# A change to a kernel

A Trainium2 kernel in Tile. Each change is traced through the code before it is run; then its result is given, and at the end why.

## The inputs

From the reference program:

~~~python
D_MODEL = 1024
BATCH = 1
SEQ = 512
DEPTH = 2
DEC_BATCH = 1
DEC_SEQ = 256
PAST_LEN = 128
GRID_W = 64
HEAD_DIM = 64
MIX_WIDTH = D_MODEL
Q_BLOCK = 128
NORM_EPS = 1e-6
A_HEADS = 4
A_KV_HEADS = 2
A_THETA = 10000.0
B_HEADS = 4
B_SUB = HEAD_DIM // 2
B_ROT = B_SUB // 4
PARTIAL_THETA = 500000.0
C_HEADS = 4
RET_THETA = 10000.0
RET_CHUNK = 128
D_HEADS = 4
W_LORA = 64
A_LORA = 64
G_LORA = 128
WKV_GN_EPS = 64e-5
D_FF = ((-(-8 * D_MODEL // 3) + 255) // 256) * 256
A_W = A_HEADS * HEAD_DIM
A_KV_W = A_KV_HEADS * HEAD_DIM
B_W = B_HEADS * HEAD_DIM
C_W = C_HEADS * HEAD_DIM
D_W = D_HEADS * HEAD_DIM
A_COLS = A_W + 2 * A_KV_W
B_COLS = 3 * B_W
C_COLS = 4 * C_W
D_SPLITS = (D_W, D_W, D_W, W_LORA, W_LORA, A_LORA, G_LORA)
D_COLS = 3 * D_W + 2 * W_LORA + A_LORA + G_LORA
IN_COLS = A_COLS + B_COLS + C_COLS + D_COLS
GROUP_OFFS = (A_COLS, A_COLS + B_COLS, A_COLS + B_COLS + C_COLS)
kernel_name = 'hybrid_bidir_parallel_heads_encoder'
_first_inputs = setup_inputs
~~~

The reference program's inputs, by name, type and shape:

~~~text
x_prompt: float32 [1, 512, 1024]
x_sample: float32 [1, 256, 1024]
norm_mix_pre: float32 [2, 1024]
norm_mix_post: float32 [2, 1024]
norm_ffn_pre: float32 [2, 1024]
norm_ffn_post: float32 [2, 1024]
w_in: float32 [2, 1024, 3392]
w_out: float32 [2, 1024, 1024]
a_q_gain: float32 [2, 64]
a_k_gain: float32 [2, 64]
b_lambda: float32 [2, 4, 32]
b_subln_gain: float32 [2, 64]
c_gn_gain: float32 [2, 256]
d_mu_prev: float32 [2, 1088]
d_mu_next: float32 [2, 1088]
d_w0: float32 [2, 2, 256]
d_w_up: float32 [2, 2, 64, 256]
d_a0: float32 [2, 256]
d_a_up: float32 [2, 64, 256]
d_g_up: float32 [2, 128, 256]
d_k_k: float32 [2, 256]
d_k_a: float32 [2, 256]
d_r_k: float32 [2, 4, 64]
d_gn_w: float32 [2, 256]
d_gn_b: float32 [2, 256]
ffn_w_gate: float32 [2, 1024, 2816]
ffn_w_up: float32 [2, 1024, 2816]
ffn_w_down: float32 [2, 2816, 1024]
~~~

## The kernel

This version passes the check below. Parts that the changes do not touch are left out, as marked.

~~~python
import math
from contextlib import ExitStack
import numpy as np
import concourse.bass as bass
import concourse.tile as tile
from concourse import mybir
from concourse._compat import with_exitstack
F32 = mybir.dt.float32
F32R = mybir.dt.float32r
BF16 = mybir.dt.bfloat16
AF = mybir.ActivationFunctionType
ALU = mybir.AluOpType
AX = mybir.AxisListType
PSUM = bass.MemoryType.PSUM
DRAM = bass.MemoryType.DRAM
P = 128
L = 2
DM = 1024
NK = DM // P
DFF = 2816
NF = DFF // P
TOK = 768
NT = TOK // P
SEQS = ((0, 512, 0, 4, 0, 8), (512, 256, 4, 2, 8, 4))
NCH = TOK // 64
EPS = 1e-6
GN_EPS = 64e-5
PIECE_D, PIECE_A, PIECE_C, PIECE_V, PIECE_B = 0, 9, 13, 21, 23
PIECE_OUT = 27
PIECE_OUTB = PIECE_OUT + 8
PIECE_FF = PIECE_OUTB + 3
NPIECE = PIECE_FF + 3 * NF
OUT_KS = (4, 5, 6, 7, 0, 1)
DEC = math.exp(-0.5) / 2
FFG = 2
PV_MP, PV_MN, PV_W0, PV_A0, PV_KK, PV_KA, PV_RK, NPV = 0, 9, 18, 22, 24, 26, 28, 30
BC_G, BC_AG, BC_BG, BC_CG, BC_LAM, NBC = 0, 4096, 4288, 4352, 4608, 4736
C_ID, C_MASK, C_BO, C_RA, C_RC, C_RB, C_STR, NC_ = 0, 128, 384, 386, 770, 1154, 1202, 1330
SLOTS = dict(raw=2, whi=3, wlo=3, E0=1, E1=1, E2=1, E3=1, E4=1, D=10, T=3, X=4, Z=3, V=2, Q=3, R=3, sm=2)
TC = dict(schedule_with_timeline_sim=True)
D_RATE, DENSE_RATE = 0.5, 1.5
FAST = (PIECE_D, PIECE_D + 2, PIECE_D + 6)
BANKS = dict(pa=2, pb=2, pS=2, pT=1, pO=1)
def rev(ap, n_dim):
    dims = [list(d) for d in ap.ap]
    st, n = dims[n_dim]
    dims[n_dim] = [-st, n]
    return bass.AP(ap.tensor, ap.offset + st * (n - 1), dims)
class Trunk:
    def __init__(self, ctx, tc, xp, xs, wp, pv, bc, par, cst, scan, strips, yp, ys):
# ... lines 51 to 55 left out
        self.G = ctx.enter_context(tc.tile_pool(name="glob", bufs=1))
        self.ps = ctx.enter_context(tc.tile_pool(name="ps", bufs=1, space=PSUM))
        self.dr = ctx.enter_context(tc.tile_pool(name="dr", bufs=1, space=DRAM))
        G = self.G
        self.cs = G.tile([P, NC_], F32, name="cs")
# ... lines 61 to 65 left out
        self.mhalf = G.tile([P, 1], F32, name="mhalf")
        nc.gpsimd.memset(self.mhalf, -0.5)
        self.hh = G.tile([P, NK, TOK], F32R, name="hh")
        self.hl = G.tile([P, NK, TOK], F32R, name="hl")
        self.nlo = 0
    def slot(self, tag, shape, name, dt=F32):
        return self.G.tile(shape, dt, name=name, tag=tag, bufs=SLOTS[tag])
    def tmp(self, name):
        return self.slot("D", [P, TOK], name)
    def tiny(self, tag, n, name, bufs=2):
        return self.G.tile([P, n], F32, name=name, tag=tag, bufs=bufs)
    def bank(self, tag, name):
        return self.ps.tile([P, 512], F32, name=name, tag=tag, bufs=BANKS[tag])
    def weave(self, streams):
        done = self.done = set()
        st = [[t, scale, gen, None] for t, scale, gen in streams]
        now = 0.0
        while st:
            ready = [x for x in st if x[3] is None or x[3] in done]
            assert ready, [x[3] for x in st]
            x = min(ready, key=lambda x: x[0])
            if x[3] is not None:
                x[3], x[0] = None, max(x[0], now)
            now = max(now, x[0])
            try:
                r = next(x[2])
            except StopIteration:
                st.remove(x)
                continue
            if isinstance(r, (int, float)):
                x[0] += r * x[1]
            elif r not in done:
                x[3] = r
    def xin(self, l, t):
        if l == 0:
            return self.xp[0, t * P:(t + 1) * P, :] if t < 4 else self.xs[0, (t - 4) * P:(t - 3) * P, :]
        return self.xd[t]
    def rsqrt(self, src, n, scale, eps, name, tag):
        nc = self.nc
        r = self.tiny(tag, n, name, 4)
        nc.vector.tensor_scalar(out=r, in0=src, scalar1=scale, scalar2=eps, op0=ALU.mult, op1=ALU.add)
        nc.gpsimd.tensor_tensor(out=r, in0=r, in1=self.mhalf.to_broadcast([P, n]), op=ALU.pow)
        return r
    def piece(self, l, idx, n=1024, tags=("whi", "wlo")):
        nc = self.nc
        raw = self.slot("raw", [P, 1024], f"raw{l}_{idx}")
        nc.sync.dma_start(out=raw[:, :n], in_=self.wp[l, idx][:, :n])
        w = 768 if tags[0] == "D" else 1024
        hi = self.slot(tags[0], [P, w], f"whi{l}_{idx}", F32R)
        lo = self.slot(tags[1], [P, w], f"wlo{l}_{idx}", F32R)
        nc.scalar.activation(hi[:, :n], raw[:, :n], AF.Copy)
        self.nlo += 1
        eng = nc.vector if idx in FAST or self.nlo % 2 == 0 else nc.gpsimd
        eng.tensor_tensor(out=lo[:, :n], in0=raw[:, :n], in1=hi[:, :n].bitcast(F32), op=ALU.subtract)
        return hi, lo
    def tok_mm(self, ps, t, parts, ncol):
        mm = self.nc.tensor.matmul
        tot = sum(len(p[2]) for p in parts) * 3
        i = 0
        for hi, lo, ks, stride, off in parts:
            for kk, k in enumerate(ks):
                c = kk * stride + off
                ah, al = self.hh[:, k, t * P:(t + 1) * P], self.hl[:, k, t * P:(t + 1) * P]
                for a, b in ((ah, hi), (ah, lo), (al, hi)):
                    mm(ps, lhsT=a, rhs=b[:, c:c + ncol], start=i == 0, stop=i == tot - 1)
                    i += 1
    def feat_mm(self, ps, hi, lo, m, tok0, n):
        mm = self.nc.tensor.matmul
        i = 0
        for k in range(NK):
            wh, wl = hi[:, k * m:(k + 1) * m], lo[:, k * m:(k + 1) * m]
            hh, hl = self.hh[:, k, tok0:tok0 + n], self.hl[:, k, tok0:tok0 + n]
            for a, b in ((wh, hh), (wh, hl), (wl, hh)):
                mm(ps, lhsT=a, rhs=b, start=i == 0, stop=i == 3 * NK - 1)
                i += 1
    def split_T(self, src, t, half):
        nc = self.nc
        pt = self.bank(("pT", "pO")[half], f"hT{t}_{half}")
        for k in range(4):
            nc.tensor.transpose(pt[:, k * P:(k + 1) * P], src[:, k * P:(k + 1) * P], self.ident)
        pv = pt.rearrange("p (k c) -> p k c", k=4)
        hi = self.hh[:, half * 4:half * 4 + 4, t * P:(t + 1) * P]
        lo = self.hl[:, half * 4:half * 4 + 4, t * P:(t + 1) * P]
        nc.scalar.activation(hi, pv, AF.Copy)
        nc.vector.tensor_tensor(out=lo, in0=pv, in1=hi.bitcast(F32), op=ALU.subtract)
    def norm_scale(self, src, name):
        ss = self.tiny("ss", 1, name, 4)
        self.nc.scalar.activation(self.junk, src, AF.Square, accum_out=ss)
        return self.rsqrt(ss, 1, 1.0 / DM, EPS, name + "r", "sr")
    def pre_norm(self, x, t, gain):
        r = self.norm_scale(x, f"p{t}")
        for half in range(2):
            c = slice(half * 512, half * 512 + 512)
            xn = self.slot("R", [P, 512], f"xn{t}_{half}")
            self.nc.vector.scalar_tensor_tensor(out=xn, in0=x[:, c], scalar=r, in1=gain[:, c], op0=ALU.mult, op1=ALU.mult)
            self.split_T(xn, t, half)
    def post_norm(self, y, x, t, gain, apart):
        nc = self.nc
        r = self.norm_scale(y, f"q{t}")
        for i in range(2):
            c = slice(512 * i, 512 * i + 512)
            g = self.slot("D", [P, 512], f"yg{t}_{i}") if apart else y[:, c]
            nc.gpsimd.tensor_tensor(out=g, in0=y[:, c], in1=gain[:, c], op=ALU.mult)
            nc.vector.scalar_tensor_tensor(out=x[:, c], in0=g, scalar=r, in1=x[:, c], op0=ALU.mult, op1=ALU.add)
    def gains(self, l, *which):
        self.junk = self.slot("T", [P, DM], f"junk{l}_{which[0]}")
        return [self.gain(l + i // 4, i % 4) for i in which]
    def gain(self, l, i):
        g = self.slot("T", [P, DM], f"gain{l}_{i}")
        self.nc.sync.dma_start(out=g, in_=self.bc[l:l + 1, BC_G + i * DM:BC_G + (i + 1) * DM].to_broadcast([P, DM]))
        return g
    def d_tile(self, l, i, tag, m=P):
        u = self.slot(tag, [P, TOK], f"u{l}_{i}")
        w = self.piece(l, PIECE_D + i, NK * m)
        for s in range(2):
            self.d_part(l, i, u, w, s, m)
        return u
    def d_part(self, l, i, u, w, s, m=P, ps=None, mm=True):
        nc = self.nc
        hi, lo = w
# ... lines 186 to 195 left out
    def pcol(self, base, i):
        return self.pvt[:, base + i:base + i + 1]
    def lora_tanh(self, lhsT, rhs, bias, name, tag="D"):
        nc = self.nc
        o = self.slot(tag, [P, TOK], name)
        for s, (t0, n, *_r) in enumerate(SEQS):
            ps = self.bank("pb", f"{name}_{s}")
            nc.tensor.matmul(ps[:, :n], lhsT=lhsT, rhs=rhs[:, t0:t0 + n], start=True, stop=True)
            nc.scalar.activation(o[:, t0:t0 + n], ps[:, :n], AF.Tanh, bias=bias, scale=0.5)
        return o
    def d_params(self, l):
# ... lines 207 to 224 left out
        self.td = self.dr.tile([12, P, 2, 2, 64], F32, name=f"td{l}")
        self.kd = self.dr.tile([2, 12, P, 2, 4, 64], F32, name=f"kd{l}")
        self.vd = self.dr.tile([TOK, 256], F32, name=f"vd{l}")
        self.yd = self.dr.tile([12, P, 4, 64], F32, name=f"yd{l}")
        self.gd = self.dr.tile([3, P, 512], F32, name=f"gd{l}")
    def d_pair(self, l, p, thwd, ad, uk, r, nts):
        nc = self.nc
        V, S, A, T = nc.vector, nc.scalar, nc.gpsimd, nc.tensor
# ... lines 233 to 241 left out
        V.tensor_scalar(out=rn, in0=rn, scalar1=1e12, scalar2=None, op0=ALU.min)
# ... lines 243 to 254 left out
        V.tensor_scalar(out=kh, in0=ta, scalar1=self.hv[:, 6 + p:7 + p], scalar2=self.hv[:, 8 + p:9 + p], op0=ALU.mult, op1=ALU.add)
        V.tensor_tensor(out=kh, in0=kh, in1=uk, op=ALU.mult)
        V.tensor_scalar(out=ta, in0=ta, scalar1=-0.5, scalar2=-0.5, op0=ALU.mult, op1=ALU.add)
# ... lines 258 to 308 left out
        pb = self.tmp(f"pb{l}_{p}")
        V.scalar_tensor_tensor(out=pb, in0=r, scalar=self.pcol(PV_RK, p), in1=kh, op0=ALU.mult, op1=ALU.mult)
# ... lines 311 to 316 left out
    def d_value(self, l, p):
        nc, S, T = self.nc, self.nc.scalar, self.nc.tensor
        uv = self.d_tile(l, 4 + p, "T")
        for s, (t0, n, tt0, ntl, *_r) in enumerate(SEQS):
            pt = self.bank("pa", f"vt{l}_{p}_{s}")
            for t in range(ntl):
                T.transpose(pt[:, t * P:(t + 1) * P], uv[:, t0 + t * P:t0 + (t + 1) * P], self.ident)
            vs = self.slot("R", [P, 512], f"vs{l}_{p}_{s}")
            S.activation(vs[:, :n], pt[:, :n], AF.Copy)
            nc.sync.dma_start(out=self.vd[t0:t0 + n, p * P:(p + 1) * P].rearrange("(t q) c -> q t c", q=P),
                              in_=vs[:, :n].rearrange("p (t c) -> p t c", c=P))
    def d_gate(self, l):
        nc = self.nc
        V, S, T = nc.vector, nc.scalar, nc.tensor
        H = (slice(0, 64), slice(64, 128))
        sg = self.d_tile(l, 8, "T")
        S.activation(sg, sg, AF.Tanh, scale=0.5)
        V.tensor_scalar(out=sg, in0=sg, scalar1=0.5, scalar2=0.5, op0=ALU.mult, op1=ALU.add)
        gup = self.lor[:, 512:768].rearrange("p (q h x) -> p q h x", q=2, h=2)
        for u in range(3):
            pg = self.bank("pa", f"g{l}_{u}")
            pgv = pg.rearrange("p (c q x) -> p c q x", c=4, q=2)
            for c in range(4):
                e = (4 * u + c) * 64
                for h in range(2):
                    T.matmul(pgv[H[1 - h], c], lhsT=sg[:, e:e + 64], rhs=gup[:, :, h, :], start=True, stop=True)
            g = self.slot("R", [P, 512], f"gs{l}_{u}")
            S.activation(g, pg, AF.Copy)
            nc.sync.dma_start(out=self.gd[u], in_=g)
    def d_inverse(self, l, p, nt):
        nc = self.nc
        V, S, A, T = nc.vector, nc.scalar, nc.gpsimd, nc.tensor
        nb = self.dr.tile([P, 2, 12, 64], F32, name=f"nb{l}_{p}")
        zb = self.dr.tile([96, 32, 32], F32, name=f"zb{l}_{p}")
        f = self.tmp(f"ntf{l}_{p}")
        V.transpose(out=f, in_=nt[0].rearrange("p c x -> p (c x)"))
# ... lines 353 to 375 left out
        zt = self.tmp(f"zt{l}_{p}")
        V.transpose(out=zt, in_=z)
# ... lines 378 to 408 left out
    def d_chain(self, l):
        nc = self.nc
        V, S, A, T = nc.vector, nc.scalar, nc.gpsimd, nc.tensor
        H = (slice(0, 64), slice(64, 128))
        units = [(h, d, q) for h in range(2) for d in range(2) for q in range(2)]
# ... lines 414 to 519 left out
    def d_final(self, l):
        nc = self.nc
        V, S, A, T = nc.vector, nc.scalar, nc.gpsimd, nc.tensor
        H = (slice(0, 64), slice(64, 128))
        for u in (2, 0, 1):
            s = 0 if u < 2 else 1
            _t, _n, _tt, _nt, c0, nch = SEQS[s]
            cb = 4 * u
            j0 = cb - c0
            v = self.tmp(f"fv{l}_{u}")
            vv = v[:, 0:512].rearrange("p (c q x) -> p c q x", c=4, q=2)
            for h in range(2):
                for q in range(2):
                    nc.sync.dma_start(out=vv[H[1 - h], :, q], in_=self.vd[cb * 64:cb * 64 + 256, (2 * q + h) * 64:(2 * q + h) * 64 + 64]
                                      .rearrange("(c t) x -> t c x", t=64))
            g = self.tmp(f"fg{l}_{u}")
            nc.sync.dma_start(out=g[:, 0:512], in_=self.gd[u])
            y, yb = self.tmp(f"y{l}_{u}"), self.tmp(f"yb{l}_{u}")
            yv = y[:, 0:512].rearrange("p (c q x) -> p c q x", c=4, q=2)
            y3 = y[:, 0:512].rearrange("p (c x) -> p c x", x=64)
            j1 = c0 + nch - 4 - j0
            bw = yb[:, 0:512].rearrange("p (c q x) -> p c q x", c=4, q=2)
            nc.sync.dma_start(out=yv, in_=self.yd[cb:cb + 4, :, 0:2].rearrange("c p q x -> p c q x"))
            nc.sync.dma_start(out=bw, in_=self.yd[j1:j1 + 4, :, 2:4].rearrange("c p q x -> p c q x"))
            A.tensor_tensor(out=vv, in0=vv, in1=self.bon[:, cb:cb + 4].unsqueeze(3).to_broadcast([P, 4, 2, 64]), op=ALU.mult)
            V.tensor_tensor(out=yv, in0=yv, in1=rev(bw, 1), op=ALU.add)
            st = self.tiny("fm", 8, f"fm{l}_{u}", 4)
            V.tensor_reduce(out=st, in_=y3, axis=AX.X, op=ALU.add)
            V.tensor_scalar(out=st, in0=st, scalar1=1.0 / 64, scalar2=None, op0=ALU.mult)
            V.tensor_tensor(out=y3, in0=y3, in1=st.unsqueeze(2).to_broadcast([P, 8, 64]), op=ALU.subtract)
            sq = yb
            S.activation(sq[:, 0:512], y[:, 0:512], AF.Square)
            vs = self.tiny("fm", 8, f"fv{l}_{u}", 4)
            V.tensor_reduce(out=vs, in_=sq[:, 0:512].rearrange("p (c x) -> p c x", x=64), axis=AX.X, op=ALU.add)
            r = self.rsqrt(vs, 8, 1.0 / 64, GN_EPS, f"fr{l}_{u}", "fr")
            V.tensor_tensor(out=y3, in0=y3, in1=r.unsqueeze(2).to_broadcast([P, 8, 64]), op=ALU.mult)
            gw = self.gnt[:, 0:128].rearrange("p (a q x) -> p a q x", a=1, q=2).to_broadcast([P, 4, 2, 64])
            gb = self.gnt[:, 128:256].rearrange("p (a q x) -> p a q x", a=1, q=2).to_broadcast([P, 4, 2, 64])
            V.tensor_tensor(out=yv, in0=yv, in1=gw, op=ALU.mult)
            V.tensor_tensor(out=yv, in0=yv, in1=gb, op=ALU.add)
            V.tensor_tensor(out=yv, in0=yv, in1=vv, op=ALU.add)
            V.tensor_tensor(out=y[:, 0:512], in0=y[:, 0:512], in1=g[:, 0:512], op=ALU.mult)
            for h in range(2):
                for q in range(2):
                    col = 768 + (2 * q + h) * 64
                    nc.sync.dma_start(out=self.od[cb * 64:cb * 64 + 256, col:col + 64].rearrange("(c t) x -> t c x", t=64),
                                      in_=yv[H[1 - h], :, q])
            yield 6
    def group_d(self, l):
        S = self.nc.scalar
        self.d_params(l)
        first = [(i, self.slot(tag, [P, TOK], f"u{l}_{i}"), self.piece(l, PIECE_D + i)) for i, tag in ((2, "X"), (6, "V"), (0, "X"))]
        bk = [[self.bank(tag, f"dz{l}_{i}_{s}") for (i, _u, _w), tag in zip(first, tags)]
              for s, tags in ((1, ("pb", "pb", "pS")), (0, ("pa", "pa", "pS")))]
        for s, c in ((1, 0), (0, 0), (0, 256)):
            for (i, u, w), ps in zip(first, bk[1 - s]):
                self.feat_mm(ps[:, c:c + 256], *w, P, SEQS[s][0] + c, 256)
                if s or c:
                    self.d_part(l, i, u, w, s, ps=ps, mm=False)
                yield 2
        (_i, k0, _w), (_i, wd, _w), (_i, r0, _w) = first
        S.activation(wd, wd, AF.Tanh)
        uk, r = [k0], [r0]
        ad = self.d_tile(l, 7, "T", 64)
        yield 3
        nt = [[self.slot("E2", [P, 12, 64], f"nt{l}_0"), self.slot("E3", [P, 12, 64], f"nt{l}_1")],
              [self.slot("E4", [P, 12, 64], f"nt{l}_2"), None]]
        g0 = self.d_pair(l, 0, wd, ad, uk[0], r[0], nt[0])
        yield next(g0)
        uk.append(self.d_tile(l, 3, "X"))
        yield next(g0)
        r.append(self.d_tile(l, 1, "X"))
        self.done.add(("d", l))
        for c in g0:
            yield c
        i0 = self.d_inverse(l, 0, nt[0])
        yield next(i0)
        nt[1][1] = self.tmp(f"nt{l}_3").rearrange("p (c x) -> p c x", x=64)
        g1 = self.d_pair(l, 1, wd, ad, uk[1], r[1], nt[1])
        for c in g1:
            yield c
            c = next(i0, None)
            if c is not None:
                yield c
        for c in i0:
            yield c
        for c in self.d_inverse(l, 1, nt[1]):
            yield c
        for c in self.d_chain(l):
            yield c
        for c in self.d_final(l):
            yield c
        self.done.add(("od", l))
    def small(self, n, name):
        return self.slot("sm", [P, 256], name)[:, :n]
    def rope(self, x, b, ct, st, out=None):
        nc = self.nc
        _p, nt, nh, d = x.shape
        w = d // 2
        H = [slice(0, w), slice(w, d)]
        for h in range(2):
            nc.vector.tensor_tensor(out=b[:, :, :, H[h]], in0=x[:, :, :, H[1 - h]], in1=st.unsqueeze(2).to_broadcast([P, nt, nh, w]), op=ALU.mult)
        out = x if out is None else out
        nc.vector.tensor_tensor(out=out, in0=x, in1=ct.unsqueeze(2).to_broadcast([P, nt, nh, d]), op=ALU.mult)
        for h, op in enumerate((ALU.subtract, ALU.add)):
            nc.gpsimd.tensor_tensor(out=out[:, :, :, H[h]], in0=out[:, :, :, H[h]], in1=b[:, :, :, H[h]], op=op)
    def table(self, base, nt, w):
        c, s = self.cs[:, base:base + nt * w], self.cs[:, base + 4 * w:base + 4 * w + nt * w // 2]
        return c.rearrange("p (t w) -> p t w", w=w), s.rearrange("p (t w) -> p t w", w=w // 2)
    def softmax_rows(self, ps, T, name, out, sums):
        nc = self.nc
        mx = self.tiny("mx", 1, name + "m", 6)
        nc.vector.tensor_reduce(out=mx, in_=ps[:, :T], axis=AX.X, op=ALU.max, negate=True)
        nc.scalar.activation(out, ps[:, :T], AF.Exp, bias=mx, accum_out=sums)
    def skewed(self, n, first, second, third):
        a, b = {}, {}
        for u in range(n + 2):
            if u < n:
                a[u] = first(u)
                yield 1.5
            if u >= 2:
                third(u - 2, b.pop(u - 2))
            if 1 <= u <= n:
                b[u - 1] = second(u - 1, a.pop(u - 1))
            yield 1.5
    def prob_T(self, pr, nt, nm):
        nc = self.nc
        pt = self.bank("pT", f"pt{nm}")
        for j in range(nt):
            nc.tensor.transpose(pt[:, j * P:(j + 1) * P], pr[:, j * P:(j + 1) * P], self.ident)
        o = self.slot("R", [P, 512], f"pT{nm}")
        nc.scalar.activation(o[:, :nt * P], pt[:, :nt * P], AF.Copy)
        return o
    def pv_mm(self, po, pT, v, nt):
        for j in range(nt):
            self.nc.tensor.matmul(po, lhsT=pT[:, j * P:(j + 1) * P], rhs=v[:, j], start=j == 0, stop=j == nt - 1)
    def pieces(self, l, idx):
        return [(*self.piece(l, idx + i), range(4 * i, 4 * i + 4), 256, 0) for i in range(2)]
    def in_proj(self, nm, tt0, nt, parts, copies, i0=0):
        for i in range(nt):
            ps = self.bank("pa", f"z{nm}_{i}")
            self.tok_mm(ps[:, 0:256], tt0 + i, parts, 256)
            for dst, a, b, sc in copies:
                self.nc.scalar.activation(dst[:, i0 + i, a:b], ps[:, a:b], AF.Copy, scale=sc)
            yield 2.6
    def prep_a(self, l, g, s):
        nc = self.nc
        t0, T, tt0, nt, *_r = SEQS[s]
        nm = f"a{l}_{g}_{s}"
        z = self.z[nm]
# ... lines 670 to 684 left out
        qT, kT = self.slot("X", [P, 2, 512], "q" + nm, F32R), self.slot("X", [P, 2, 512], "k" + nm, F32R)
        pt = self.bank("pT", "tq" + nm)
# ... lines 687 to 694 left out
        pt = self.bank("pT", "tk" + nm)
# ... lines 696 to 699 left out
        self.qk[nm] = qT, kT
        yield 2
    def att_a(self, l, g, s):
        nc = self.nc
        t0, T, tt0, nt, *_r = SEQS[s]
        nm = f"a{l}_{g}_{s}"
        z, (qT, kT) = self.z.pop(nm), self.qk.pop(nm)
        po = self.bank("pO", "o" + nm)
        sums = self.tiny("sums", 16, "sum" + nm)[:, :2 * nt]
        def first(i):
            pr = self.slot("Q", [P, 2, 512], f"p{nm}_{i}")
            for h in range(2):
                ps = self.bank("pS", f"s{nm}_{i}_{h}")
                for k in range(2):
                    nc.tensor.matmul(ps[:, :T], lhsT=qT[:, h, i * P:(i + 1) * P], rhs=kT[:, k, :T], start=k == 0, stop=k == 1)
                self.softmax_rows(ps, T, f"x{nm}_{i}_{h}", pr[:, h, :T], sums[:, 2 * i + h:2 * i + h + 1])
            return pr
        def second(i, pr):
            return [self.prob_T(pr[:, h], nt, f"{nm}_{i}_{h}") for h in range(2)]
        def third(i, pT):
            for h in range(2):
                c = (2 * i + h) * 64
                self.pv_mm(po[:, c:c + 64], pT[h], z[:, :, 192:256], nt)
# ... lines 723 to 730 left out
        yield 1
    def prep_c(self, l, g, s):
        nc = self.nc
        t0, T, tt0, nt, *_r = SEQS[s]
        nm = f"c{l}_{g}_{s}"
# ... lines 736 to 746 left out
        yield 2
        qT, kT = self.slot("X", [P, 512], "q" + nm, F32R), self.slot("X", [P, 2, 512], "k" + nm, F32R)
        lo = slice(64, 128)
        pt = self.bank("pT", "tq" + nm)
        for i in range(nt):
            nc.tensor.transpose(pt[:, i * P:(i + 1) * P], xf[:, i, 0:2].rearrange("p a d -> p (a d)"), self.ident)
        nc.scalar.activation(qT[:, :T], pt[:, :T], AF.Copy)
        nc.vector.tensor_tensor(out=qT[lo, :T], in0=pt[lo, :T], in1=qT[lo, :T].bitcast(F32), op=ALU.subtract)
        yield 2
        pt = self.bank("pT", "tk" + nm)
        for i in range(nt):
            nc.tensor.transpose(pt[:, i * P:(i + 1) * P], xf[:, i, 2:4].rearrange("p a d -> p (a d)"), self.ident)
        nc.scalar.activation(kT[:, 0, :T], pt[:, :T], AF.Copy, scale=0.125)
        nc.vector.scalar_tensor_tensor(out=kT[:, 1, :T], in0=pt[:, :T], scalar=0.125, in1=kT[:, 0, :T].bitcast(F32),
                                       op0=ALU.mult, op1=ALU.subtract)
        self.qk[nm] = qT, kT
        yield 2
    def att_c(self, l, g, s):
        nc = self.nc
        t0, T, tt0, nt, *_r = SEQS[s]
        nm = f"c{l}_{g}_{s}"
        z, (qT, kT), strip = self.z.pop(nm), self.qk.pop(nm), self.strip[g]
        w = []
        for j in range(nt):
# ... lines 771 to 773 left out
            for k in range(2):
                nc.tensor.matmul(ps[:, :T], lhsT=kT[:, k, j * P:(j + 1) * P], rhs=qT[:, :T], start=k == 0, stop=k == 1)
            nc.vector.tensor_tensor(out=wt[:, j % 2, :T], in0=ps[:, :T], in1=strip[:, 384 - P * j:384 - P * j + T], op=ALU.mult)
            w.append(wt[:, j % 2])
            yield 1.5
# ... lines 779 to 786 left out
        nc.scalar.activation(sq[:, :nt * 64], po[:, :nt * 64], AF.Square)
        ss = self.tiny("as", 8, f"ss{nm}")[:, :nt]
        nc.vector.tensor_reduce(out=ss, in_=sq[:, :nt * 64].rearrange("p (i d) -> p i d", d=64), axis=AX.X, op=ALU.add)
        r = self.rsqrt(ss, nt, 1.0 / 64, EPS, f"r{nm}", "ar")
        o = self.small(256, f"o{nm}")[:, :nt * 64].rearrange("p (i d) -> p i d", d=64)
        nc.vector.tensor_tensor(out=o, in0=pov, in1=r.unsqueeze(2).to_broadcast([P, nt, 64]), op=ALU.mult)
        nc.vector.tensor_tensor(out=o, in0=o, in1=z[:, :nt, 192:256], op=ALU.mult)
        nc.sync.dma_start(out=self.od[t0:t0 + T, 512 + g * 64:512 + (g + 1) * 64].rearrange("(i q) d -> q i d", q=P), in_=o)
        yield 1
    def zb(self, g, s):
        return self.z[f"b{g}_0"] if s == 0 else self.z["b_1"][:, 2 * g:2 * g + 2]
    def prep_b(self, l, g, s):
        nc = self.nc
        t0, T, tt0, nt, *_r = SEQS[s]
        zt = self.zb(g, s)[:, :nt]
        x = zt.rearrange("p t (h d) -> p t h d", h=8)
        b = self.small(256, f"b{l}_{g}_{s}")[:, :nt * 64].rearrange("p (t h d) -> p t h d", t=nt, h=8)
        self.rope(x[:, :, :, 0:8], b, *self.table(C_RB, nt, 8))
        yield 2
        bd = self.dr.tile([2, P, 4, T], F32, name=f"bd{l}_{g}_{s}")
        for a in range(2):
            pt = self.bank("pb", f"tb{l}_{g}_{s}_{a}")
            for i in range(nt):
                nc.tensor.transpose(pt[:, i * P:(i + 1) * P], zt[:, i, a * P:(a + 1) * P], self.ident)
            hi, lo = [self.slot("R", [P, 512], f"s{n}{l}_{g}_{s}_{a}", F32R)[:, :T] for n in "hl"]
            nc.scalar.activation(hi, pt[:, :T], AF.Copy)
            nc.vector.tensor_tensor(out=lo, in0=pt[:, :T], in1=hi.bitcast(F32), op=ALU.subtract)
            for e, src in enumerate((hi, lo)):
                dst = bd[a, :, e:4:2] if a == 0 else bd[a, :, 2 * e:2 * e + 2]
                nc.sync.dma_start(out=dst, in_=src.bitcast(F32).unsqueeze(1).to_broadcast([P, 2, T]))
            yield 2
        for h in range(2):
            nm = f"b{l}_{g}_{s}_{h}"
            j = (4 if s else 0) + 2 * g + h
            yield ("attb", l, j - 2)
            if s == 0:
                qT, kT = self.slot("X", [P, 2, 512], "q" + nm, F32R), self.slot("X", [P, 2, 512], "k" + nm, F32R)
            else:
                f = self.slot("X", [P, 4, 256], "qk" + nm, F32R)
                qT, kT = f[:, 0:2], f[:, 2:4]
            for a, dst in enumerate((qT, kT)):
                nc.sync.dma_start(out=dst.bitcast(F32), in_=bd[a, 64 * h:64 * h + 64].rearrange("(c d) e t -> (d e) c t", c=2))
            self.qk[nm] = qT, kT
            self.done.add(("prepb", l, j))
            yield 0.5
    def att_b(self, l, g, s, h):
        nc = self.nc
        t0, T, tt0, nt, *_r = SEQS[s]
        nm = f"b{l}_{g}_{s}_{h}"
        qT, kT = self.qk.pop(nm)
        po = self.bank("pO", "o" + nm)
        sums = self.tiny("sums", 16, "sum" + nm)
        vb = self.vb[s]
        def first(i):
            pr = self.slot("Q", [P, 2, 512], f"p{nm}_{i}")
            for c in range(2):
                ps = self.bank("pS", f"s{nm}_{i}_{c}")
                nc.tensor.matmul(ps[:, :T], lhsT=qT[:, c, i * P:(i + 1) * P], rhs=kT[:, c, :T], start=True, stop=True)
                self.softmax_rows(ps, T, f"x{nm}_{i}_{c}", pr[:, c, :T], sums[:, 8 * c + i:8 * c + i + 1])
            r = self.tiny("mx", 1, f"rr{nm}_{i}", 6)
            nc.vector.reciprocal(r, sums[:, 8 + i:9 + i])
            nc.vector.scalar_tensor_tensor(out=r, in0=r, scalar=self.nlam, in1=sums[:, i:i + 1], op0=ALU.mult, op1=ALU.mult)
            nc.vector.scalar_tensor_tensor(out=pr[:, 0, :T], in0=pr[:, 1, :T], scalar=r, in1=pr[:, 0, :T], op0=ALU.mult, op1=ALU.add)
            return pr
        def second(i, pr):
            return self.prob_T(pr[:, 0], nt, f"{nm}_{i}")
        def third(i, pT):
            c = (2 * g + h) * 64
            self.pv_mm(po[:, i * 64:i * 64 + 64], pT, vb[:, :, c:c + 64], nt)
        for c in self.skewed(nt, first, second, third):
            yield c
        nc.vector.reciprocal(sums[:, :nt], sums[:, :nt])
        if h == 0:
            self.ob = self.slot("Z", [P, 4, 2, 64], f"ob{nm}")
        o3 = self.ob[:, :nt, h]
        sq = self.small(256, "sq" + nm)[:, :nt * 64]
        nc.vector.tensor_tensor(out=o3, in0=po[:, :nt * 64].rearrange("p (u d) -> p u d", d=64),
                                in1=sums[:, :nt].unsqueeze(2).to_broadcast([P, nt, 64]), op=ALU.mult)
        nc.scalar.activation(sq.rearrange("p (u d) -> p u d", d=64), o3, AF.Square)
        ss = self.tiny("as", 8, "ss" + nm)[:, :nt]
        nc.vector.tensor_reduce(out=ss, in_=sq.rearrange("p (u d) -> p u d", d=64), axis=AX.X, op=ALU.add)
        r = self.rsqrt(ss, nt, 1.0 / 64, EPS, "r" + nm, "ar")
        nc.vector.tensor_tensor(out=o3, in0=o3, in1=r.unsqueeze(2).to_broadcast([P, nt, 64]), op=ALU.mult)
        nc.gpsimd.tensor_tensor(out=o3, in0=o3, in1=self.bg.unsqueeze(1).to_broadcast([P, nt, 64]), op=ALU.mult)
        yield 2
        if h == 1:
            self.split_o(2 + g, [self.ob[:, i].rearrange("p h d -> p (h d)") for i in range(nt)], t0, f"b{l}_{g}_{s}")
            yield 1
    def split_o(self, k, tiles, t0, name):
        nc = self.nc
        n = len(tiles) * P
        pt = self.bank("pb", f"oT{name}")
        for t, o in enumerate(tiles):
            nc.tensor.transpose(pt[:, t * P:(t + 1) * P], o, self.ident)
        hi = self.hh[:, k, t0:t0 + n]
        nc.scalar.activation(hi, pt[:, :n], AF.Copy)
        nc.vector.tensor_tensor(out=self.hl[:, k, t0:t0 + n], in0=pt[:, :n], in1=hi.bitcast(F32), op=ALU.subtract)
    def att_params(self, l):
        nc = self.nc
        ab = self.tiny("ab", 512, f"ab{l}", 1)
        nc.sync.dma_start(out=ab, in_=self.bc[l:l + 1, BC_AG:BC_LAM].to_broadcast([P, 512]))
        self.ag = ab[:, 0:192]
        self.bg = ab[:, BC_BG - BC_AG:BC_BG - BC_AG + 64]
        cg = ab[:, BC_CG - BC_AG:BC_CG - BC_AG + 256]
        lam_init = 0.8 - 0.6 * math.exp(-0.3 * l)
        lt = self.small(256, f"lam{l}")
        nc.sync.dma_start(out=lt[:, 0:128], in_=self.bc[l:l + 1, BC_LAM:NBC].to_broadcast([P, 128]))
        lp = lt[:, 0:128].rearrange("p (a d) -> p a d", a=4)
        lv = lt[:, 128:192].rearrange("p (a d) -> p a d", a=2)
        nc.vector.tensor_tensor(out=lv, in0=lp[:, 0:4:2], in1=lp[:, 1:4:2], op=ALU.mult)
        le = self.tiny("le", 2, f"le{l}")
        nc.vector.tensor_reduce(out=le, in_=lv, axis=AX.X, op=ALU.add)
        nc.scalar.activation(le, le, AF.Exp)
        self.nlam = self.tiny("nlam", 1, f"nlam{l}")
        nc.vector.tensor_tensor(out=self.nlam, in0=le[:, 1:2], in1=le[:, 0:1], op=ALU.subtract)
        nc.vector.tensor_scalar(out=self.nlam, in0=self.nlam, scalar1=-lam_init, scalar2=None, op0=ALU.add)
        nc.vector.tensor_scalar(out=self.bg, in0=self.bg, scalar1=1.0 - lam_init, scalar2=None, op0=ALU.mult)
        nc.vector.tensor_scalar(out=cg, in0=cg, scalar1=0.5, scalar2=None, op0=ALU.mult)
        self.cg = cg.rearrange("p (h d) -> p h d", h=4)
    def units(self):
        return [("c", g, s) for g in range(4) for s in range(2)] + [("a", g, s) for g in range(2) for s in range(2)]
    def dense(self, l):
        nc = self.nc
        yield ("d", l)
        for p in range(2):
            self.d_value(l, p)
            yield 8
        self.d_gate(l)
        yield 10
        for i, (kind, g, s) in enumerate(self.units()):
            yield ("att", l, i - 3)
            if s == 0:
                w = self.pieces(l, (PIECE_C if kind == "c" else PIECE_A) + 2 * g)
                if kind == "c":
                    self.strip[g] = self.slot("V", [P, 896], f"strip{l}_{g}")
                    nc.sync.dma_start(out=self.strip[g], in_=self.strips[g])
            t0, T, tt0, nt, *_r = SEQS[s]
            nm = f"{kind}{l}_{g}_{s}"
            z = self.z[nm] = self.slot("Z", [P, 4, 256], "z" + nm)
            for c in self.in_proj(nm, tt0, nt, w, [(z, 0, 256, 1.0)]):
                yield c
            self.done.add(("z", l, i))
        n = len(self.units())
        w = self.pieces(l, PIECE_V)
        yield ("att", l, 7)
        for s, (t0, T, tt0, nt, *_r) in enumerate(SEQS):
            v = self.vb[s] = self.slot("V", [P, nt, 256], f"vb{l}_{s}")
            for c in self.in_proj(f"v{l}_{s}", tt0, nt, w, [(v, 0, 256, 1.0)]):
                yield c
        for g in range(2):
            w = self.pieces(l, PIECE_B + 2 * g)
            for s, (t0, T, tt0, nt, *_r) in enumerate(SEQS):
                if s == 0:
                    yield ("att", l, n - 3 + 2 * g)
                    z, i0 = self.slot("Z", [P, 4, 256], f"zb{l}_{g}"), 0
                    self.z[f"b{g}_0"] = z
                else:
                    if g == 0:
                        yield ("att", l, n - 2)
                        self.z["b_1"] = self.slot("Z", [P, 4, 256], f"zb{l}_s")
                    z, i0 = self.z["b_1"], 2 * g
                for c in self.in_proj(f"b{l}_{g}_{s}", tt0, nt, w, [(z, 0, P, 32 ** -0.5), (z, P, 256, 1.0)], i0):
                    yield c
                self.done.add(("zb", l, g, s))
        yield ("att", l, n - 1)
        yield ("od", l)
        for k in OUT_KS:
            o = self.slot("T", [P, NT, P], f"ol{l}_{k}")
            nc.sync.dma_start(out=o, in_=self.od[:, k * P:(k + 1) * P].rearrange("(t q) c -> q t c", q=P))
            for t0, m in ((0, 4), (4, 2)):
                self.split_o(k, [o[:, t0 + t] for t in range(m)], t0 * P, f"{l}_{k}_{t0}")
            yield 1.5
        self.y = [self.slot(f"E{t}" if t < 5 else "V", [P, DM], f"y{l}_{t}") for t in range(NT)]
        for c in range(4):
            for x in self.out_first(l, 0, c):
                yield x
        self.done.add(("out", l))
    def out_first(self, l, s, c):
        w = [(*self.piece(l, PIECE_OUT + 2 * c + i, 768), OUT_KS[3 * i:3 * i + 3], 256, 0) for i in range(2)]
        for t in range(SEQS[s][2], SEQS[s][2] + SEQS[s][3]):
            ps = self.bank("pa", f"op{l}_{c}_{t}")
            self.tok_mm(ps[:, 0:256], t, w, 256)
            self.nc.scalar.activation(self.y[t][:, c * 256:(c + 1) * 256], ps[:, 0:256], AF.Copy)
            yield 2
    def prep(self, l):
        for i, (kind, g, s) in enumerate(self.units()):
            yield ("z", l, i)
            yield ("att", l, i - 2)
            for c in (self.prep_c if kind == "c" else self.prep_a)(l, g, s):
                yield c
            self.done.add(("prep", l, i))
        for s in range(2):
            for g in range(2):
                yield ("zb", l, g, s)
                for c in self.prep_b(l, g, s):
                    yield c
    def att(self, l):
        n = len(self.units())
        self.done |= {("att", l, i) for i in range(-3, 0)}
        for i, (kind, g, s) in enumerate(self.units()):
            yield ("prep", l, i)
            for c in (self.att_c if kind == "c" else self.att_a)(l, g, s):
                yield c
            self.done.add(("att", l, i))
            if i >= n - 2:
                self.done.add(("attb", l, i - n))
        for s in range(2):
            for g in range(2):
                for h in range(2):
                    j = 4 * s + 2 * g + h
                    yield ("prepb", l, j)
                    for c in self.att_b(l, g, s, h):
                        yield c
                    self.done.add(("attb", l, j))
            self.done.add(("o", l, s))
    def out(self, l):
        nc = self.nc
# ... lines 1004 to 1006 left out
        self.x1 = [self.dr.tile([P, DM], F32, name=f"x1{l}_{t}") for t in range(NT)]
        for s, (t0, T, tt0, nt, *_r) in enumerate(SEQS):
            yield ("o", l, s)
            late = None
            for t in range(tt0, tt0 + nt):
                x = self.slot("Z", [P, DM], f"xm{l}_{t}")
                nc.sync.dma_start(out=x, in_=self.xin(l, t))
# ... lines 1014 to 1022 left out
                if late:
                    self.pre_norm(*late, g_pre)
                late = x, t
                yield 3
                if s == 0:
                    for c in self.out_first(l, 1, t):
                        yield c
            self.pre_norm(*late, g_pre)
    def mixers(self, l):
        self.z, self.qk, self.strip, self.vb = {}, {}, {}, [None, None]
        self.od = self.dr.tile([TOK, DM], F32, name=f"od{l}")
        self.att_params(l)
        self.weave([(0, D_RATE, self.group_d(l)), (50, DENSE_RATE, self.dense(l)), (50, 1.0, self.prep(l)), (50, 1.0, self.att(l)),
                    (50, 1.0, self.out(l))])
    def ffn_up(self, l, f, seqs, wg, wu, th, ah, al):
        nc = self.nc
        for s in seqs:
            t0, n, *_r = SEQS[s]
            c = slice(t0, t0 + n)
            pg = self.bank("pS" if len(seqs) < 2 else "pb", f"fg{l}_{f}_{s}")
            self.feat_mm(pg[:, :n], *wg, P, t0, n)
            nc.scalar.activation(th[:, c], pg[:, :n], AF.Tanh, scale=0.5)
            nc.vector.scalar_tensor_tensor(out=th[:, c], in0=th[:, c], scalar=1.0, in1=pg[:, :n], op0=ALU.add, op1=ALU.mult)
        for s in seqs:
            t0, n, *_r = SEQS[s]
            c = slice(t0, t0 + n)
            pu = self.bank("pS", f"fu{l}_{f}_{s}")
            self.feat_mm(pu[:, :n], *wu, P, t0, n)
            nc.vector.scalar_tensor_tensor(out=th[:, c], in0=th[:, c], scalar=0.5, in1=pu[:, :n], op0=ALU.mult, op1=ALU.mult)
        c = slice(SEQS[seqs[0]][0], SEQS[seqs[-1]][0] + SEQS[seqs[-1]][1])
        nc.scalar.activation(ah[:, c], th[:, c], AF.Copy)
        nc.vector.tensor_tensor(out=al[:, c], in0=th[:, c], in1=ah[:, c].bitcast(F32), op=ALU.subtract)
    def ffn_down(self, l, f0, t, act, wd):
        nc = self.nc
        for n in range(2):
            ps = self.bank("pa", f"dn{l}_{f0}_{t}_{n}")
            i, tot = 0, 3 * len(act)
            for (ah, al), (wh, wl) in zip(act, wd):
                a = ah[:, t * P:(t + 1) * P], al[:, t * P:(t + 1) * P]
# ... lines 1062 to 1070 left out
    def ffn(self, l):
        nc = self.nc
        last = l + 1 == L
        if not last:
            self.xd = [self.dr.tile([P, DM], F32, name=f"xd{l}_{t}") for t in range(NT)]
        for f0 in range(0, NF, FFG):
# ... lines 1077 to 1080 left out
            order = ((1,), (0,)) if fin else ((0,), (1,)) if f0 == 0 else ((0, 1),)
            ws = wd = None
            for seqs in order:
                if ws is None:
                    ws = []
                    for j, f in enumerate(range(f0, f0 + FFG)):
                        ws.append([self.piece(l, PIECE_FF + 3 * f + i, tags=("Q", "Q") if len(order) > 1 and j and i else ("whi", "wlo")) for i in range(2)])
                        self.ffn_up(l, f, seqs, *ws[j], *tiles[j])
                    wd = [self.piece(l, PIECE_FF + 3 * f + 2, tags=("X", "X")) for f in range(f0, f0 + FFG)]
                    if fin:
                        g_post, g_next = (*self.gains(l, 3), None) if last else self.gains(l, 3, 4)
                else:
                    for j, f in enumerate(range(f0, f0 + FFG)):
# ... lines 1094 to 1111 left out
    def run(self):
        nc = self.nc
        g, = self.gains(0, 0)
        for t in (4, 5, 0, 1, 2, 3):
            x = self.slot("Z", [P, DM], f"x0_{t}")
            nc.sync.dma_start(out=x, in_=self.xin(0, t))
            self.pre_norm(x, t, g)
        for l in range(L):
            self.mixers(l)
            self.ffn(l)
@with_exitstack
def hybrid_trunk_kernel(ctx: ExitStack, tc: tile.TileContext, *args):
    Trunk(ctx, tc, *args).run()
AX_ORDER = np.arange(64).reshape(2, 2, 16).transpose(1, 0, 2).reshape(64)
# ... lines 1126 to 1129 left out
    def cols(c):
        return w_in[:, :, c].reshape(L, NK, P, len(c)).transpose(0, 2, 1, 3)
# ... lines 1132 to 1209 left out
    def angles(pos, dim, theta):
        inv = np.float32(theta) ** (-np.arange(0, dim, 2, dtype=np.float32) / np.float32(dim))
        return (pos.astype(np.float32)[:, None] * inv[None, :]).astype(np.float32).astype(np.float64)
# ... lines 1213 to 1216 left out
    def put(base, a):
        w = a.shape[1]
        c[:, base:base + 4 * w] = a.reshape(4, P, w).transpose(1, 0, 2).reshape(P, 4 * w)
# ... lines 1220 to 1235 left out
_INS = ["xp", "xs", "wp", "pv", "bc", "par", "cst", "scan", "strips"]
_OUTS = [((1, 512, 1024), "float32"), ((1, 256, 1024), "float32")]
def kernel(**inputs):
# ... lines 1239 to 1243 left out
    for name in _INS:
        a = np.ascontiguousarray(laid[name])
        arrays[f"in_{name}_dram"] = a
        args.append(nc.dram_tensor(f"in_{name}_dram", a.shape, mybir.dt.from_np(a.dtype), kind="ExternalInput").ap())
    for i, (shape, dtype) in enumerate(_OUTS):
        dt = mybir.dt.from_np(np.dtype(dtype))
        args.append(nc.dram_tensor(f"out_{i}_dram", shape, dt, kind="ExternalOutput").ap())
# ... lines 1251 to 1255 left out
~~~

## The check

Each version is built for the chip and then run in the instruction-level simulator with its race detector on. The run must end, and the outputs must be finite and agree with the reference within bounds. A version can fail by a data race, a semaphore race, a deadlock, NaN or inf, wrong values, a read of memory that it has not written, or a refusal by the build. The simulator fills memory that was never written with NaN and refuses most reads of bytes that still belong to an earlier tile. Tile gives a tile its slot at its first write; tiles of one tag take their slots in the order in which the code first writes them, while other ready work may be reordered; a deadlock over slots is found when the kernel is built. The race detector takes semaphore waits and drains, with what follows from them, as order. Queue order serves between TensorE's matmuls and transposes, except in the row-tile case below; on another engine it does not order a compute instruction's write after an earlier compute instruction's read, whatever the distance. It also counts as data races, when nothing orders them, two engines on one PSUM bank and 32-partition quadrant, reads included; two matmuls from different row tiles of one tiling mode into one bank and quadrant; and two Pool instructions in which different Q7 cores both read or both write the same 16 partitions, the cores being counted from each operand's start partition. A wait on an engine's compute instruction covers its earlier compute instructions. Most reads of SBUF or PSUM bytes last written under another tensor's name are refused, padding included.

## Change 1, to the kernel above

~~~diff
--- before.py
+++ after.py
@@ -38,7 +38,10 @@
 C_ID, C_MASK, C_BO, C_RA, C_RC, C_RB, C_STR, NC_ = 0, 128, 384, 386, 770, 1154, 1202, 1330
 SLOTS = dict(raw=2, whi=3, wlo=3, E0=1, E1=1, E2=1, E3=1, E4=1, D=10, T=3, X=4, Z=3, V=2, Q=3, R=3, sm=2)
 TC = dict(schedule_with_timeline_sim=True)
-D_RATE, DENSE_RATE = 0.5, 1.5
+D_RATE, DENSE_RATE = 0.38, 1.5
+UNITS = "cab"
+VB_AT = 0
+OP_COST = 4
 FAST = (PIECE_D, PIECE_D + 2, PIECE_D + 6)
 BANKS = dict(pa=2, pb=2, pS=2, pT=1, pO=1)
 def rev(ap, n_dim):
@@ -605,6 +608,7 @@
             yield c
         for c in self.d_inverse(l, 1, nt[1]):
             yield c
+        yield ("dv", l)
         for c in self.d_chain(l):
             yield c
         for c in self.d_final(l):
@@ -793,19 +797,17 @@
         nc.vector.tensor_tensor(out=o, in0=o, in1=z[:, :nt, 192:256], op=ALU.mult)
         nc.sync.dma_start(out=self.od[t0:t0 + T, 512 + g * 64:512 + (g + 1) * 64].rearrange("(i q) d -> q i d", q=P), in_=o)
         yield 1
-    def zb(self, g, s):
-        return self.z[f"b{g}_0"] if s == 0 else self.z["b_1"][:, 2 * g:2 * g + 2]
     def prep_b(self, l, g, s):
         nc = self.nc
         t0, T, tt0, nt, *_r = SEQS[s]
-        zt = self.zb(g, s)[:, :nt]
+        zt = self.z.pop(f"b{l}_{g}_{s}")[:, :nt]
         x = zt.rearrange("p t (h d) -> p t h d", h=8)
         b = self.small(256, f"b{l}_{g}_{s}")[:, :nt * 64].rearrange("p (t h d) -> p t h d", t=nt, h=8)
         self.rope(x[:, :, :, 0:8], b, *self.table(C_RB, nt, 8))
         yield 2
         bd = self.dr.tile([2, P, 4, T], F32, name=f"bd{l}_{g}_{s}")
         for a in range(2):
-            pt = self.bank("pb", f"tb{l}_{g}_{s}_{a}")
+            pt = self.bank("pT", f"tb{l}_{g}_{s}_{a}")
             for i in range(nt):
                 nc.tensor.transpose(pt[:, i * P:(i + 1) * P], zt[:, i, a * P:(a + 1) * P], self.ident)
             hi, lo = [self.slot("R", [P, 512], f"s{n}{l}_{g}_{s}_{a}", F32R)[:, :T] for n in "hl"]
@@ -815,20 +817,18 @@
                 dst = bd[a, :, e:4:2] if a == 0 else bd[a, :, 2 * e:2 * e + 2]
                 nc.sync.dma_start(out=dst, in_=src.bitcast(F32).unsqueeze(1).to_broadcast([P, 2, T]))
             yield 2
-        for h in range(2):
-            nm = f"b{l}_{g}_{s}_{h}"
-            j = (4 if s else 0) + 2 * g + h
-            yield ("attb", l, j - 2)
-            if s == 0:
-                qT, kT = self.slot("X", [P, 2, 512], "q" + nm, F32R), self.slot("X", [P, 2, 512], "k" + nm, F32R)
-            else:
-                f = self.slot("X", [P, 4, 256], "qk" + nm, F32R)
-                qT, kT = f[:, 0:2], f[:, 2:4]
-            for a, dst in enumerate((qT, kT)):
-                nc.sync.dma_start(out=dst.bitcast(F32), in_=bd[a, 64 * h:64 * h + 64].rearrange("(c d) e t -> (d e) c t", c=2))
-            self.qk[nm] = qT, kT
-            self.done.add(("prepb", l, j))
-            yield 0.5
+        self.bd[g, s] = bd
+    def load_b(self, l, g, s, h):
+        nm = f"b{l}_{g}_{s}_{h}"
+        bd = self.bd[g, s]
+        if s == 0:
+            qT, kT = self.slot("X", [P, 2, 512], "q" + nm, F32R), self.slot("X", [P, 2, 512], "k" + nm, F32R)
+        else:
+            f = self.slot("X", [P, 4, 256], "qk" + nm, F32R)
+            qT, kT = f[:, 0:2], f[:, 2:4]
+        for a, dst in enumerate((qT, kT)):
+            self.nc.sync.dma_start(out=dst.bitcast(F32), in_=bd[a, 64 * h:64 * h + 64].rearrange("(c d) e t -> (d e) c t", c=2))
+        self.qk[nm] = qT, kT
     def att_b(self, l, g, s, h):
         nc = self.nc
         t0, T, tt0, nt, *_r = SEQS[s]
@@ -904,7 +904,7 @@
         nc.vector.tensor_scalar(out=cg, in0=cg, scalar1=0.5, scalar2=None, op0=ALU.mult)
         self.cg = cg.rearrange("p (h d) -> p h d", h=4)
     def units(self):
-        return [("c", g, s) for g in range(4) for s in range(2)] + [("a", g, s) for g in range(2) for s in range(2)]
+        return [(kind, g, s) for kind in UNITS for g in range(4 if kind == "c" else 2) for s in range(2)]
     def dense(self, l):
         nc = self.nc
         yield ("d", l)
@@ -912,43 +912,33 @@
             self.d_value(l, p)
             yield 8
         self.d_gate(l)
+        self.done.add(("dv", l))
         yield 10
-        for i, (kind, g, s) in enumerate(self.units()):
-            yield ("att", l, i - 3)
+        units = self.units()
+        n = 0
+        for i, (kind, g, s) in enumerate(units):
+            if kind != "b":
+                yield ("att", l, n - 3)
+                n += 1
+            elif s == 0 and g == VB_AT:
+                w = self.pieces(l, PIECE_V)
+                for s2, (t0, T, tt0, nt, *_r) in enumerate(SEQS):
+                    v = self.vb[s2] = self.slot("V", [P, nt, 256], f"vb{l}_{s2}")
+                    for c in self.in_proj(f"v{l}_{s2}", tt0, nt, w, [(v, 0, 256, 1.0)]):
+                        yield c
             if s == 0:
-                w = self.pieces(l, (PIECE_C if kind == "c" else PIECE_A) + 2 * g)
+                w = self.pieces(l, {"c": PIECE_C, "a": PIECE_A, "b": PIECE_B}[kind] + 2 * g)
                 if kind == "c":
                     self.strip[g] = self.slot("V", [P, 896], f"strip{l}_{g}")
                     nc.sync.dma_start(out=self.strip[g], in_=self.strips[g])
             t0, T, tt0, nt, *_r = SEQS[s]
             nm = f"{kind}{l}_{g}_{s}"
             z = self.z[nm] = self.slot("Z", [P, 4, 256], "z" + nm)
-            for c in self.in_proj(nm, tt0, nt, w, [(z, 0, 256, 1.0)]):
+            for c in self.in_proj(nm, tt0, nt, w, [(z, 0, P, 32 ** -0.5), (z, P, 256, 1.0)] if kind == "b" else [(z, 0, 256, 1.0)]):
                 yield c
             self.done.add(("z", l, i))
-        n = len(self.units())
-        w = self.pieces(l, PIECE_V)
-        yield ("att", l, 7)
-        for s, (t0, T, tt0, nt, *_r) in enumerate(SEQS):
-            v = self.vb[s] = self.slot("V", [P, nt, 256], f"vb{l}_{s}")
-            for c in self.in_proj(f"v{l}_{s}", tt0, nt, w, [(v, 0, 256, 1.0)]):
-                yield c
-        for g in range(2):
-            w = self.pieces(l, PIECE_B + 2 * g)
-            for s, (t0, T, tt0, nt, *_r) in enumerate(SEQS):
-                if s == 0:
-                    yield ("att", l, n - 3 + 2 * g)
-                    z, i0 = self.slot("Z", [P, 4, 256], f"zb{l}_{g}"), 0
-                    self.z[f"b{g}_0"] = z
-                else:
-                    if g == 0:
-                        yield ("att", l, n - 2)
-                        self.z["b_1"] = self.slot("Z", [P, 4, 256], f"zb{l}_s")
-                    z, i0 = self.z["b_1"], 2 * g
-                for c in self.in_proj(f"b{l}_{g}_{s}", tt0, nt, w, [(z, 0, P, 32 ** -0.5), (z, P, 256, 1.0)], i0):
-                    yield c
-                self.done.add(("zb", l, g, s))
-        yield ("att", l, n - 1)
+        n = n - 1
+        yield ("att", l, n)
         yield ("od", l)
         for k in OUT_KS:
             o = self.slot("T", [P, NT, P], f"ol{l}_{k}")
@@ -967,29 +957,33 @@
             ps = self.bank("pa", f"op{l}_{c}_{t}")
             self.tok_mm(ps[:, 0:256], t, w, 256)
             self.nc.scalar.activation(self.y[t][:, c * 256:(c + 1) * 256], ps[:, 0:256], AF.Copy)
-            yield 2
+            yield OP_COST
     def prep(self, l):
+        n = 0
         for i, (kind, g, s) in enumerate(self.units()):
             yield ("z", l, i)
-            yield ("att", l, i - 2)
-            for c in (self.prep_c if kind == "c" else self.prep_a)(l, g, s):
+            if kind != "b":
+                yield ("att", l, n - 2)
+            for c in {"a": self.prep_a, "b": self.prep_b, "c": self.prep_c}[kind](l, g, s):
                 yield c
-            self.done.add(("prep", l, i))
+            if kind != "b":
+                self.done.add(("prep", l, n))
+                n += 1
         for s in range(2):
             for g in range(2):
-                yield ("zb", l, g, s)
-                for c in self.prep_b(l, g, s):
-                    yield c
+                for h in range(2):
+                    j = 4 * s + 2 * g + h
+                    yield ("att", l, n - 2 + j) if j < 2 else ("attb", l, j - 2)
+                    self.load_b(l, g, s, h)
+                    self.done.add(("prepb", l, j))
+                    yield 0.5
     def att(self, l):
-        n = len(self.units())
         self.done |= {("att", l, i) for i in range(-3, 0)}
-        for i, (kind, g, s) in enumerate(self.units()):
+        for i, (kind, g, s) in enumerate(u for u in self.units() if u[0] != "b"):
             yield ("prep", l, i)
             for c in (self.att_c if kind == "c" else self.att_a)(l, g, s):
                 yield c
             self.done.add(("att", l, i))
-            if i >= n - 2:
-                self.done.add(("attb", l, i - n))
         for s in range(2):
             for g in range(2):
                 for h in range(2):
@@ -1029,7 +1023,7 @@
                         yield c
             self.pre_norm(*late, g_pre)
     def mixers(self, l):
-        self.z, self.qk, self.strip, self.vb = {}, {}, {}, [None, None]
+        self.z, self.qk, self.strip, self.bd, self.vb = {}, {}, {}, {}, [None, None]
         self.od = self.dr.tile([TOK, DM], F32, name=f"od{l}")
         self.att_params(l)
         self.weave([(0, D_RATE, self.group_d(l)), (50, DENSE_RATE, self.dense(l)), (50, 1.0, self.prep(l)), (50, 1.0, self.att(l)),
~~~

### Trace

1. The hunks in order.
- Constants: `D_RATE` 0.5→0.38. New `UNITS="cab"`, `VB_AT=0`, `OP_COST=4`.
- `group_d`: `yield ("dv", l)` before `d_chain`.
- `prep_b`: `zb` is removed, `zt` comes from `self.z.pop`, and the transposes move from bank tag `pb` (2) to `pT` (1). The load loop becomes `load_b`, with `bd` kept in `self.bd`.
- `units`: the b units are appended.
- `dense`: marks `dv`, and one loop covers c, a, V and b. Four b tiles of tag Z (3 slots), `vb` in tag V (2), `pa` banks.
- `out_first`: yields 4 instead of 2.
- `prep`, `att`: counters and marks are renumbered.
- `mixers`: `self.bd` is created.

2. Indices. `units()` gives c for i=0..7, a for i=8..11 and b for i=12..15. In `dense`, `n` counts non-b units: at i=0 the wait is `("att", l, -3)`, which `att` seeds. At i=11 it is `("att", l, 8)`, after which n=12. After the loop `n = n - 1` gives 11, the last mark set by `att`. `prep` marks `("prep", l, 0..11)`, and `att` enumerates the same 12 non-b units. With b last, i equals n for all of them.

3. Waits of the b loads. After `prep`'s loop n=12. j=0 waits att 10, j=1 waits att 11, and j=2..7 wait attb 0..5. The removed marks attb -2 and -1 were set at att 10 and 11, so the waits are the same ones. `att` marks `attb` j after consuming `prepb` j and running `att_b`. No wait names a mark that is never set, so `assert ready` has no cause there.

4. Can `dv` stop the weave? `group_d` marks `("d", l)` before it reaches `yield ("dv", l)`. `dense` waits only for `("d", l)`, then emits `d_value` twice and `d_gate`, then marks `dv`. Nothing in that stretch waits for the chain. The faster rate could otherwise put a read of `vd` ahead of its write in program order, and this wait closes that. The body of `d_chain` is left out, but `d_final`, which reads `vd` and `gd`, follows it too.

5. Names and shapes. `dense` stores under `nm = f"{kind}{l}_{g}_{s}"`, for example `b0_0_1`, and `prep_b` pops `f"b{l}_{g}_{s}"`: the same key. The tile is [128,4,256], and `[:, :nt]` with nt=2 for s=1 reads rows 0 and 1, which `in_proj` with i0=0 writes. Columns 0..127 are scaled by 32**-0.5 and 128..255 by 1.0, as before. `w` is loaded at s==0. For g=0 the V pieces bind `w` first, then the `if s == 0` line rebinds it to PIECE_B, so the b projection uses the right weights. The V loop uses `s2`, so `s` is unchanged; `T, tt0, nt` are set again by `t0, T, tt0, nt, *_r = SEQS[s]`. PIECE_B+2 and +3 are 25 and 26, below PIECE_OUT=27.

6. Does `split_o(2 + g, ...)` overwrite `hh` chunks 2 and 3 before the last projection reads them? That write sits in `att_b`, before which `att` waits for `prepb` j. `load_b` is emitted only after `prep` has passed `("z", l, 15)`. All projections, V included, and the d tiles are emitted earlier, so Tile sees the write as the later access. Closed. The `split_o` calls in `dense` come after att 11 and `od`.

7. Tag Z, 3 slots, with b units carrying no `att` wait. Unit 12 needs z9's slot, unit 13 z10's, unit 14 z11's, and unit 15 that of unit 12. Is there a cycle through the single `pT` bank? If `prep_b`'s transpose came first in the code order of `pT` while its `zt` waited for a slot, and the attention that frees the slot still needed `pT` for `prob_T`, the two would wait for ever. For unit 12, `prep` must finish unit 11, which waited for att 9, so z9's readers are all emitted by then. Units 13 and 14 have no such explicit wait, so the weave clock decides.

8. Take T0 as the emission of att 8. `dense`: z11 costs 2·2.6·1.5=7.8. V costs 6·3.9=23.4, to 31.2. b12 costs 15.6, to 46.8; b13 7.8, to 54.6; b14 15.6, to 70.2. `att`: unit 9 (nt=2) costs about 3+6+1=10. Unit 10 (nt=4) costs 6+9+1=16, to T0+26, and unit 11 10, to T0+36. `prep_a`'s yields are partly left out; prep 11 starts after att 9, and at a few units of 2 it is finished before att 10 ends. `prep_b(12)` cannot start before 46.8, `prep_b(13)` before 54.6 or `prep_b(14)` before 70.2. By then att 10 and 11 are emitted whole. The V projection supplies most of the distance, and any delay of `dense` widens it.

9. Unit 15 takes the slot of b12. `prep_b(12)` costs 2+2+2=6 from 46.8, to 52.8, before `dense` starts unit 15 at 70.2. The later `ob` tiles follow `prep_b` of every unit. Closed.

10. Tag R, 3 slots. An `att_a` unit can hold two `prob_T` results across a yield. If `prep_b` then took `hi` and waited for `lo` while holding `pT`, the release would come from `third`, emitted before the next `second` in `skewed`. `pv_mm` needs `pO` and no `pT`. The wait resolves even on overlap.

11. Tag V. `vb` is now emitted after att 8 (the wait of unit 11), so strips 2 and 3, last read in att 6 and 7, are finished. The old explicit wait on att 7 is implied. y5 is first written in `out_first(l, 1, ...)`, after `("o", l, 0)`, when the readers of `vb[0]` are all emitted.

12. Tag X. `load_b` waits on the same attention marks as before, two tiles each for s=0 and one for s=1, in 4 slots. The c and a preps keep their `n - 2` wait. Closed.

13. `pT` in `prep_b`. The tile is 512 fp32, one bank; allocation, transposes, the ScalarE copy and the VectorE subtract are emitted with no yield between them. The subtract reads `hi`, so it follows the copy on the same bank; the Trainium skill's PSUM page makes two engines on one bank and quadrant at once a collision, and this data dependency separates them. The fp32 transpose and the one PSUM input per VectorE instruction are legal. The bank total stays 2+2+2+1+1=8.

14. `bd`. Four DRAM tiles under distinct names are kept in `self.bd[g, s]`, each written by both halves and both `e` before `load_b` reads it. The data passes between DMAs, and the Trainium skill's DMA page says queue order is no order there. The tile's tracked read-after-write dependency makes the load wait for the stores' completion.

15. Rates. `OP_COST` slows output emission relative to `att_b`, so fewer `pre_norm` tiles of tags R and `pO` can pile up inside one `att_b`. A faster `group_d` releases its X and V tiles earlier in the order. `d_chain`, `d_pair` and the head of `out` are partly left out, so their tags cannot be counted; that remains the open risk, as a slot deadlock.

16. Weighing. Marks, keys, shapes and the `hh` order close on printed lines. The riskiest new access is `prep_b`'s transpose into the single `pT` bank from a `zt` whose Z slot must first be freed. It is closed by the wait `("att", l, n - 2)` for unit 12, and by the distance of step 8, most of it the V projection's length, for units 13 and 14. The forecast is a pass, with a slot deadlock as the main alternative.

Verdict before the run: it passes the check (chance of passing: 80 in 100).

### Result

The version passed the check.

## Why change 1 passed

A near version produced NaN or inf:

~~~text
NonfiniteError: vd0_254 has 4096 nan elements, 50%
~~~

From that version to this one:

~~~diff
--- before.py
+++ after.py
@@ -42,5 +42,5 @@
 UNITS = "cab"
 VB_AT = 0
-OP_COST = 2
+OP_COST = 4
 FAST = (PIECE_D, PIECE_D + 2, PIECE_D + 6)
 BANKS = dict(pa=2, pb=2, pS=2, pT=1, pO=1)
@@ -609,4 +609,5 @@
         for c in self.d_inverse(l, 1, nt[1]):
             yield c
+        yield ("dv", l)
         for c in self.d_chain(l):
             yield c
@@ -912,4 +913,5 @@
             yield 8
         self.d_gate(l)
+        self.done.add(("dv", l))
         yield 10
         units = self.units()
~~~

The place most likely to break was the order in which the weave emits the writes and reads of `self.vd`. `d_value` stores columns `p * P:(p + 1) * P` for `p` 0 and 1 from `dense`, while `group_d` runs on its own clock. `D_RATE` fell from 0.5 to 0.38, which moves `group_d` earlier. Tile can order a read only after writes already emitted, so a read emitted first gets unwritten DRAM. That unwritten memory holds NaN comes from the check.

`yield ("dv", l)` before `d_chain` holds every later read until `self.done.add(("dv", l))`, set after both `d_value` calls and `d_gate`. `dense` waits only for `("d", l)` before that mark, so no cycle arises.

The near version lacked both lines and reported `vd0_254 has 4096 nan elements, 50%`, an access of 8192 elements. A `d_final` read of `vd` covers 256 × 64 = 16384, so the failing read is likely in the left-out part of `d_chain`. Half unwritten fits one column half stored and the `p = 1` half not yet. `OP_COST` also differs, but it acts only in `out_first`, after `od`. In the kernel before the change, `D_RATE` 0.5 likely kept the chain late enough.

On a chip. No chip run of this version is shown, and a pass in the simulator leaves that open.

The trace in hindsight. Step 4 decided the case: it named the `vd` read ahead of its write and the wait that closes it. Step 11 is false at "strips 2 and 3, last read in att 6 and 7": strip 2 belongs to c units 4 and 5, so its last read is in att 5; strip 3's is in att 7. Its conclusion stands. Step 16 is false in calling the `pT` transpose "the riskiest new access": the near version's NaN was in `vd`, and the `dv` wait is what removes it.

Step 15 rested on left-out lines and a guess about piling up. The pass settles its slot-deadlock doubt, and those of steps 7 to 10, for the build. The `yield` sums of step 8 recount correctly.

To carry over. When a change shifts the rates of interleaved emission streams, list each DRAM tile that one stream writes and another reads, and find the explicit mark that puts all its writes before the first read.
